# Transformer block: gated convolution, forgetting attention, convolutional feed-forward network, three RMS norms

A Trainium2 kernel in Tile, and a series of changes to it. Each change is traced through the code, then its result is given.

The kernel keeps activations feature-major, and most fp32 products are three TensorE matmuls over a rounded high part and a low remainder of each operand (`mm3`). Weights arrive in the fixed order of `stream`: `chunk` prefetches `AHEAD` entries into three `raw` slots, asserts the expected name, and splits the weight with ScalarE and VectorE. Attention handles 32 units of pair, head and query block: `scores` builds negated scores in PSUM, takes their minimum and exponentiates, `transp` transposes the probabilities, and `attend` multiplies by v, while the remaining projections in `fill` are interleaved. The mixing, `wo`, up and down loops follow, with pools closed and new ones opened between stages, and the last norm is applied in two halves by `fin_out`. Tile orders tile accesses and slot reuse, and `keep` holds matmuls, pinned loads and stores in program order.

## The reference

~~~python
import jax, jax.numpy as jnp
from jax import lax
import numpy as np
D_MODEL = 1024
BATCH = 1
SEQ = 512
DEPTH = 1
CHUNK = 64
CONV_WIDTH = D_MODEL // 2
CONV_GROUPS = 8
CONV_K = 3
ATTN_HEADS = 8
HEAD_DIM = 64
ATTN_WIDTH = ATTN_HEADS * HEAD_DIM
N_BRANCH = 2
Q_BLOCK = 128
FFN_HIDDEN = 2816
FFN_CONV_K = 3
EPS = 1e-6
IN_SPLITS = (CONV_WIDTH, CONV_WIDTH, CONV_WIDTH, ATTN_WIDTH, ATTN_WIDTH, ATTN_WIDTH, ATTN_HEADS, N_BRANCH * D_MODEL)
IN_WIDTH = sum(IN_SPLITS)
kernel_name = "hybrid_gated_conv_fox_convffn"
def rms_norm(x, g):
    x32 = x.astype(jnp.float32)
    y = x32 * lax.rsqrt(jnp.mean(x32 * x32, axis=-1, keepdims=True) + EPS)
    return y.astype(x.dtype) * g
def causal_dwconv(x, w):
    K = w.shape[0]
    S = x.shape[1]
    xp = jnp.pad(x, ((0, 0), (K - 1, 0), (0, 0)))
    y = xp[:, K - 1:K - 1 + S, :] * w[K - 1]
    for k in range(K - 1):
        y = y + xp[:, k:k + S, :] * w[k]
    return y
def forgetting_attention(q, k, v, log_f):
    B, S, H, hd = q.shape
    scale = 1.0 / np.sqrt(hd).astype(np.float32)
    F = jnp.cumsum(log_f, axis=1).transpose(0, 2, 1)
    qh = q.transpose(0, 2, 1, 3).astype(jnp.float32) * scale
    kh = k.transpose(0, 2, 1, 3).astype(jnp.float32)
    vh = v.transpose(0, 2, 1, 3).astype(jnp.float32)
    nb = S // Q_BLOCK
    q_blocks = qh.reshape(B, H, nb, Q_BLOCK, hd).transpose(2, 0, 1, 3, 4)
    fq_blocks = F.reshape(B, H, nb, Q_BLOCK).transpose(2, 0, 1, 3)
    k_pos = jnp.arange(S)
    def one_block(args):
        q_blk, fq_blk, i = args
        q_pos = i * Q_BLOCK + jnp.arange(Q_BLOCK)
        s = jnp.einsum('bhqd,bhkd->bhqk', q_blk, kh) + fq_blk[..., None] - F[:, :, None, :]
        s = jnp.where(k_pos[None, :] <= q_pos[:, None], s, -jnp.inf)
        p = jax.nn.softmax(s, axis=-1)
        return jnp.einsum('bhqk,bhkd->bhqd', p, vh)
    o = lax.map(one_block, (q_blocks, fq_blocks, jnp.arange(nb)))
    o = o.transpose(1, 0, 3, 2, 4).reshape(B, S, H * hd)
    return o.astype(q.dtype)
def setup_inputs(seed: int = 0) -> dict:
    key = jax.random.key(seed)
    ks = jax.random.split(key, 16)
    f32 = jnp.float32
    L = DEPTH
    x = jax.random.normal(ks[0], (BATCH, SEQ, D_MODEL), f32)
    norm_mix_g = 1.0 + 0.02 * jax.random.normal(ks[1], (L, D_MODEL), f32)
    w_in = jax.random.normal(ks[2], (L, D_MODEL, IN_WIDTH), f32) * D_MODEL ** -0.5
    b_f = 2.0 + 0.5 * jax.random.normal(ks[3], (L, ATTN_HEADS), f32)
    b_gate = 0.02 * jax.random.normal(ks[4], (L, N_BRANCH * D_MODEL), f32)
    conv_mix_w = jax.random.normal(ks[5], (L, CONV_K, CONV_WIDTH), f32) * CONV_K ** -0.5
    w_out_conv = jax.random.normal(ks[6], (L, CONV_WIDTH, D_MODEL), f32) * CONV_WIDTH ** -0.5
    w_out_attn = jax.random.normal(ks[7], (L, ATTN_WIDTH, D_MODEL), f32) * ATTN_WIDTH ** -0.5
    w_o = jax.random.normal(ks[8], (L, D_MODEL, D_MODEL), f32) * D_MODEL ** -0.5
    norm_ffn_g = 1.0 + 0.02 * jax.random.normal(ks[9], (L, D_MODEL), f32)
    w_up = jax.random.normal(ks[10], (L, D_MODEL, 2 * FFN_HIDDEN), f32) * D_MODEL ** -0.5
    conv_ffn_w = jax.random.normal(ks[11], (L, FFN_CONV_K, 2 * FFN_HIDDEN), f32) * FFN_CONV_K ** -0.5
    w_down = jax.random.normal(ks[12], (L, FFN_HIDDEN, D_MODEL), f32) * FFN_HIDDEN ** -0.5
    norm_f_g = 1.0 + 0.02 * jax.random.normal(ks[13], (D_MODEL,), f32)
    return {"x": x, "norm_mix_g": norm_mix_g, "w_in": w_in, "b_f": b_f, "b_gate": b_gate,
            "conv_mix_w": conv_mix_w, "w_out_conv": w_out_conv, "w_out_attn": w_out_attn,
            "w_o": w_o, "norm_ffn_g": norm_ffn_g, "w_up": w_up, "conv_ffn_w": conv_ffn_w,
            "w_down": w_down, "norm_f_g": norm_f_g}
def reference(x, norm_mix_g, w_in, b_f, b_gate, conv_mix_w, w_out_conv, w_out_attn,
              w_o, norm_ffn_g, w_up, conv_ffn_w, w_down, norm_f_g):
    B, S, _ = x.shape
    split_idx = list(np.cumsum(IN_SPLITS)[:-1])
    for l in range(DEPTH):
        h = rms_norm(x, norm_mix_g[l])
        proj = h @ w_in[l]
        cb, cc, cin, q, k, v, f_logit, g_logit = jnp.split(proj, split_idx, axis=-1)
        u = causal_dwconv(cc * cin, conv_mix_w[l])
        y_conv = (cb * u) @ w_out_conv[l]
        log_f = jax.nn.log_sigmoid((f_logit + b_f[l]).astype(jnp.float32))
        o = forgetting_attention(q.reshape(B, S, ATTN_HEADS, HEAD_DIM),
                                 k.reshape(B, S, ATTN_HEADS, HEAD_DIM),
                                 v.reshape(B, S, ATTN_HEADS, HEAD_DIM), log_f)
        y_attn = o @ w_out_attn[l]
        gates = jax.nn.sigmoid(g_logit + b_gate[l])
        g_conv, g_attn = jnp.split(gates, 2, axis=-1)
        x = x + (g_conv * y_conv + g_attn * y_attn) @ w_o[l]
        h = rms_norm(x, norm_ffn_g[l])
        up = causal_dwconv(h @ w_up[l], conv_ffn_w[l])
        a, b = jnp.split(up, 2, axis=-1)
        x = x + (jax.nn.silu(a) * b) @ w_down[l]
    return rms_norm(x, norm_f_g)
_drawn_inputs = setup_inputs
def setup_inputs(seed=0):
    import zlib
    import numpy as np
    out = dict(_drawn_inputs(seed))
    spreads = {}
    factors = {'norm_mix_g': 2.673, 'b_gate': 8.0, 'norm_ffn_g': 11.562, 'norm_f_g': 7.506}
    for name, (base, spread) in spreads.items():
        noise = np.random.default_rng([zlib.crc32(name.encode()), seed]).standard_normal(out[name].shape)
        drawn = base * np.exp(spread * noise) if base else spread * noise
        out[name] = __import__('jax').numpy.asarray(drawn.astype(out[name].dtype))
    for name, factor in factors.items():
        out[name] = (out[name] * factor).astype(out[name].dtype)
    return out
~~~

## The kernel

This version passes the check below.

~~~python
from contextlib import ExitStack
import concourse.bass as bass
import concourse.tile as tile
from concourse import mybir
from concourse.masks import make_identity
from concourse._compat import with_exitstack
F32 = mybir.dt.float32
F32R = mybir.dt.float32r
AF = mybir.ActivationFunctionType
ALU = mybir.AluOpType
P = 128
D = 1024
S = 512
KB = D // P
NT = S // P
H = 8
HD = 64
CW = 512
FFN = 2816
NP = FFN // P
EPS = 1e-6
PIN = True
OUT_CUTS = ((0, 1, 0, 0), (1, 3, 0, 1), (6, 8, 1, 1), (3, 5, 0, 0), (5, 6, 0, 0))
AHEAD = 2
NWARM = 10
NPP = 4
NCT = 5
BIG = 1e30
G1, G2, GF, BG, CM, CF, BF = 0, 8, 16, 24, 40, 52, 184
ME, MO = 185, 186
NV = 187
VW = 4 * HD + H
WC = 2 * (S + H)
@with_exitstack
def block_kernel(ctx, tc, xT, vecs, wv, win, wmix, wo, wup, wdn, outT):
    nc = tc.nc
    PSUM = bass.MemoryType.PSUM
    cp = ctx.enter_context(tc.tile_pool(name="cp", bufs=1))
    wp = ctx.enter_context(tc.tile_pool(name="wp", bufs=2))
    ps = ctx.enter_context(tc.tile_pool(name="ps", bufs=1, space=PSUM))
    def keep(ins):
        return tc.keep_in_program_order(ins) if PIN else ins
    def bank(i, name):
        return ps.tile([P, S], F32, tag=f"b{i}", name=name)
    def ring(*ids):
        st = [0]
        def f(name):
            st[0] += 1
            return bank(ids[(st[0] - 1) % len(ids)], name)
        return f
    vec = cp.tile([P, NV], F32, tag="vec", name="vec")
    nc.gpsimd.dma_start(vec, vecs)
    def col(i):
        return vec[:, i : i + 1]
    ident = cp.tile([P, P], F32, tag="ident", name="ident")
    make_identity(nc, ident)
    ones = cp.tile([P, P], F32, tag="ones", name="ones")
    nc.vector.memset(ones, 1.0)
    strip = cp.tile([P, S], F32, tag="strip", name="strip")
    nc.gpsimd.memset(strip, 0.0)
    nc.gpsimd.affine_select(
        out=strip[:, 3 * P :],
        in_=strip[:, 3 * P :],
        compare_op=ALU.is_ge,
        fill=BIG,
        base=0,
        pattern=[[-1, P]],
        channel_multiplier=1,
    )
    tbl = cp.tile([P, 1], F32, tag="tbl", name="tbl")
    nc.scalar.activation(tbl, ones[:, :1], AF.Exp)
    warm = bank(7, "warm")
    for i in range(NWARM):
        keep(nc.tensor.matmul(warm[:, :P], ones, ones, start=True, stop=True))
    def wi(i):
        return (f"in{i}", win[i], D)
    conv_i = [[4 + i, 8 + i, i] for i in range(4)]
    qk_i = [[12 + i, 16 + i] for i in range(4)]
    early = qk_i[0] + qk_i[1]
    late = conv_i[0] + qk_i[2] + conv_i[1] + qk_i[3] + conv_i[2] + conv_i[3] + [20, 28]
    stream = [(f"v{kb}", wv[kb], S + H) for kb in range(KB)]
    stream += [wi(i) for i in early + late]
    for j in range(KB):
        if j:
            stream += [wi(20 + j), wi(28 + j)]
        stream.append((f"mix{j}", wmix[j], D))
    stream += [(f"wo{j}", wo[j], D) for j in range(KB)]
    stream += [(f"up{j}", wup[j], D) for j in range(2 * NP)]
    for j in range(KB):
        for c in range(3):
            a, b = 8 * c * P, min(8 * c + 8, NP) * P
            stream.append((f"dn{j}{c}", wdn[j, :, a:b], b - a))
    raws = []
    def chunk(name, hl=None):
        n0 = chunk.n
        chunk.n += 1
        for k in range(len(raws), min(n0 + AHEAD, len(stream) - 1) + 1):
            nm, src, nc_ = stream[k]
            raw = wp.tile([P, WC], F32, tag="raw", name=f"raw_{nm}", bufs=3)[:, :nc_]
            keep((nc.scalar if k == 0 else nc.sync).dma_start(raw, src))
            raws.append(raw)
        nm, _, ncol = stream[n0]
        assert nm == name, (nm, name)
        raw = raws[n0]
        hi, lo = hl or [
            wp.tile([P, WC], F32R, tag=f"w{x}", name=f"w{x}_{name}", bufs=2)[:, :ncol] for x in "hl"
        ]
        if n0 == 0:
            nc.vector.tensor_copy(hi, raw)
        else:
            nc.scalar.activation(hi, raw, AF.Copy)
        nc.vector.tensor_sub(lo, raw, hi.bitcast(F32))
        return hi, lo
    chunk.n = 0
    def mm3(out, wh, wl, xh, xl, start, stop):
        keep(nc.tensor.matmul(out, wh, xh, start=start, stop=False))
        keep(nc.tensor.matmul(out, wl, xh, start=False, stop=False))
        keep(nc.tensor.matmul(out, wh, xl, start=False, stop=stop))
    ex = cp.tile([P, NT], F32, tag="ex", name="ex")
    nc.gpsimd.memset(ex, -0.5)
    def rstd_col(sums, n, bc, name):
        pc = bank(bc, f"pc_{name}")
        for i, sq in enumerate(sums):
            for t in range(n):
                keep(nc.tensor.matmul(
                    pc[:, t : t + 1], sq[:, t * P : (t + 1) * P], ones[:, 0:1],
                    start=i == 0 and t == 0, stop=i == len(sums) - 1 and t == n - 1,
                ))
        ms = cp.tile([P, NT], F32, tag="ms", name=f"ms_{name}", bufs=2)
        nc.vector.tensor_scalar(ms[:, :n], pc[:, :n], 1.0 / D, EPS, op0=ALU.mult, op1=ALU.add)
        rc = cp.tile([P, NT], F32, tag="rc", name=f"rc_{name}", bufs=2)
        nc.gpsimd.tensor_tensor(rc[:, :n], ms[:, :n], ex[:, :n], op=ALU.pow)
        return rc
    def rstd_bc(rc, n, bb, name):
        pb = bank(bb, f"pb_{name}")
        for t in range(n):
            keep(nc.tensor.matmul(
                pb[:, t * P : (t + 1) * P], rc[:, t : t + 1].to_broadcast([P, P]), ident,
                start=True, stop=True,
            ))
        return pb
    def rstd_sb(pb, name):
        rb = cp.tile([P, S], F32, tag="rb", name=f"rb_{name}")
        nc.scalar.activation(rb, pb, AF.Copy)
        return rb
    ab = ExitStack()
    abp = ab.enter_context(tc.tile_pool(name="abp", bufs=1))
    xgh = abp.tile([P, KB, S], F32R, tag="xgh", name="xgh")
    xgl = abp.tile([P, KB, S], F32R, tag="xgl", name="xgl")
    oth = abp.tile([P, 4, S], F32R, tag="oth", name="oth")
    otl = abp.tile([P, 4, S], F32R, tag="otl", name="otl")
    ych = abp.tile([P, 4, S], F32R, tag="ych", name="ych")
    ycl = abp.tile([P, 4, S], F32R, tag="ycl", name="ycl")
    at = ExitStack()
    ap = at.enter_context(tc.tile_pool(name="ap", bufs=1, side="right"))
    def ct(name):
        return ap.tile([P, S], F32, tag="ct", name=name, bufs=NCT)
    vh = ap.tile([P, NT, 4, 3, HD], F32R, tag="vh", name="vh")
    vl = ap.tile([P, NT, 4, 3, HD], F32R, tag="vl", name="vl")
    for t in (vh, vl):
        nc.gpsimd.memset(t.bitcast(F32)[:, :, :, 1, :], 0.0)
    ssq = cp.tile([P, S], F32, tag="ssq", name="ssq1")
    pa = [bank(t, f"pa{t}") for t in range(NT)]
    pb_ = [bank(4 + t, f"pb{t}") for t in range(NT // 2)]
    pb = [pb_[t // 2][:, (t % 2) * 4 * HD : (t % 2 + 1) * 4 * HD] for t in range(NT)]
    xs2 = None
    for kb in range(KB):
        if kb % 2 == 0:
            xs2 = ap.tile([P, 2, S], F32, tag="qt" if kb < 4 else "ka", name=f"xs{kb}", bufs=2)
        xs = xs2[:, kb % 2, :]
        keep(nc.sync.dma_start(xs, xT[:, kb, :]))
        wh, wl = chunk(f"v{kb}")
        nc.scalar.activation(xgh[:, kb, :], xs, AF.Copy, scale=col(G1 + kb))
        nc.vector.scalar_tensor_tensor(
            xgl[:, kb, :], xs, col(G1 + kb), xgh.bitcast(F32)[:, kb, :], op0=ALU.mult, op1=ALU.subtract
        )
        if kb == 0:
            nc.scalar.activation(ssq, xs, AF.Square)
        else:
            sq = ap.tile([P, S], F32, tag="pp", name=f"sq{kb}", bufs=NPP)
            nc.scalar.activation(sq, xs, AF.Square)
            nc.gpsimd.tensor_add(ssq, ssq, sq)
        def vmm(t, x, w, start, stop):
            xt = x[:, kb, t * P : (t + 1) * P]
            keep(nc.tensor.matmul(pa[t][:, :VW], xt, w[:, :VW], start=start, stop=stop))
            keep(nc.tensor.matmul(
                pb[t], xt, w[:, VW:], start=start and t % 2 == 0, stop=stop and t % 2 == 1
            ))
        trio = ((xgh, wh), (xgh, wl), (xgl, wh))
        if kb == 0:
            for i, (x, w) in enumerate(trio):
                for t in range(NT):
                    vmm(t, x, w, i == 0, False)
        else:
            for t in range(NT):
                for i, (x, w) in enumerate(trio):
                    vmm(t, x, w, False, kb == KB - 1 and i == 2)
                if (kb, t) == (KB - 1, 0):
                    rc1 = rstd_col([ssq], NT, 6, "n1")
    def proj(idx, name, evac, bank):
        st = {}
        def half(i):
            if i == 0:
                st["w"] = chunk(f"in{idx}")
                st["p"] = bank(f"p_{name}")
            wh, wl = st["w"]
            for kb in range(4 * i, 4 * i + 4):
                ks = slice(kb * P, (kb + 1) * P)
                mm3(st["p"], wh[:, ks], wl[:, ks], xgh[:, kb, :], xgl[:, kb, :], kb == 0, kb == KB - 1)
            if i == 1:
                evac(st["p"])
        return [lambda: half(0), lambda: half(1)]
    QB = [ap.tile([P, 2, S], F32R, tag=f"qb{i}", name=f"qb{i}") for i in range(2)]
    KBt = [ap.tile([P, 2, S], F32R, tag=f"kb{i}", name=f"kb{i}") for i in range(2)]
    AUX = (HD, 0)
    for t in (*QB, *KBt):
        tf = t.bitcast(F32)
        nc.gpsimd.memset(tf[HD : HD + 4, 0, :], 1.0)
        nc.gpsimd.memset(tf[:HD, 1, :], 0.0)
        nc.gpsimd.memset(tf[:4, 1, :], 1.0)
    QT, KA = {}, {}
    def put_f(dst, f0):
        keep(nc.sync.dma_start(dst.bitcast(F32), fr[f0 : f0 + H + 1 : H, :].bitcast(F32)))
    def evac_qk(pr, isq, late=None):
        def f(p):
            nm = f"{'q' if isq else 'k'}{pr}"
            t = ct(f"t_{nm}")
            if isq:
                nc.vector.scalar_tensor_tensor(t, p, -(HD ** -0.5), rb1, op0=ALU.mult, op1=ALU.mult)
            else:
                nc.vector.tensor_mul(t, p, rb1)
            a = ap.tile([P, 2, S], F32R, tag="qt" if isq else "ka", name=f"a_{nm}", bufs=2)
            b = (QB if isq else KBt)[pr % 2]
            (QT if isq else KA)[pr] = a
            af = a.bitcast(F32)
            for e in range(2):
                own, other = slice(e * HD, (e + 1) * HD), slice((1 - e) * HD, (2 - e) * HD)
                second = (b[own, e, :], a[other, e, :])
                cp2, lo = second if isq else second[::-1]
                nc.scalar.activation(a[own, e, :], t[own, :], AF.Copy)
                nc.gpsimd.tensor_scalar(cp2, t[own, :], 1.0, 0.0, op0=ALU.mult, op1=ALU.add)
                nc.vector.tensor_sub(lo, t[own, :], af[own, e, :])
                f0 = 2 * pr + e + (0 if not isq else 2 * H)
                r = AUX[e] + (0 if isq else 2)
                aux = (b[r : r + 2, e, :], f0)
                if late is None:
                    put_f(*aux)
                else:
                    late.append(aux)
        return f
    def taps(u, z, w):
        nc.scalar.activation(u, z, AF.Copy, scale=col(w + 2))
        nc.vector.scalar_tensor_tensor(
            u[:, 1:], z[:, : S - 1], col(w + 1), u[:, 1:], op0=ALU.mult, op1=ALU.add
        )
        nc.vector.scalar_tensor_tensor(
            u[:, 2:], z[:, : S - 2], col(w), u[:, 2:], op0=ALU.mult, op1=ALU.add
        )
    cst = {}
    def evac_cc(i):
        def f(p):
            cst[i] = ct(f"cc{i}")
            nc.vector.tensor_mul(cst[i], p, rb1)
        return f
    def evac_cin(i):
        def f(p):
            z, u = ct(f"z{i}"), ct(f"u{i}")
            nc.vector.tensor_mul(z, p, rb1)
            nc.gpsimd.tensor_mul(z, z, cst[i])
            taps(u, z, CM + 3 * i)
            cst[i] = u
        return f
    def evac_cb(i):
        def f(p):
            y = ct(f"y{i}")
            nc.vector.tensor_mul(y, p, rb1)
            nc.gpsimd.tensor_mul(y, y, cst[i])
            nc.scalar.activation(ych[:, i, :], y, AF.Copy)
            nc.vector.tensor_sub(ycl[:, i, :], y, ych.bitcast(F32)[:, i, :])
        return f
    PT, PA = {}, {}
    KR = (HD + 4, P)
    def scores(pr, e, qb):
        n = (qb + 1) * P
        nn = max(n, 256)
        qs = slice(qb * P, (qb + 1) * P)
        s = bank_s(f"s{pr}{e}{qb}")
        keep(nc.tensor.matmul(s[:, :nn], QT[pr][:, e, qs], KA[pr][:, e, :nn], start=True, stop=False))
        keep(nc.tensor.matmul(
            s[:, :nn], QB[pr % 2][: KR[e], e, qs], KBt[pr % 2][: KR[e], e, :nn], start=False, stop=True
        ))
        m = ap.tile([P, 4], F32, tag="m", name=f"m{pr}{e}{qb}", bufs=6)
        nc.vector.tensor_tensor_reduce(
            s[:, :n], s[:, :n], strip[:, S - n :], 1.0, 3.0e38, ALU.add, ALU.min, m[:, 0:1]
        )
        pt = ap.tile([P, S], F32, tag="pp", name=f"pp{pr}{e}{qb}", bufs=NPP)
        nc.scalar.activation(
            pt[:, :n], s[:, :n], AF.Exp, scale=-1.0, bias=m[:, 0:1], accum_out=m[:, 1:2]
        )
        nc.vector.reciprocal(m[:, 2:3], m[:, 1:2])
        nc.gpsimd.tensor_scalar(pt[:, :n], pt[:, :n], m[:, 2:3], 0.0, op0=ALU.mult, op1=ALU.add)
        PA[pr, e, qb] = pt
    def transp(pr, e, qb):
        n = (qb + 1) * P
        half, r = qb // 2, qb % 2
        if r == 0:
            PT[pr, e, half] = [
                ap.tile([P, 2 * half + 2, 2 * P], F32R, tag=f"pt{x}{half}", name=f"pt{x}{pr}{e}{half}", bufs=2) for x in "hl"
            ]
        th, tl = PT[pr, e, half]
        pt = PA.pop((pr, e, qb))
        tp = bank_t(f"tp{pr}{e}{qb}")
        for kb in range(qb + 1):
            ks = slice(kb * P, (kb + 1) * P)
            keep(nc.tensor.transpose(tp[:, ks], pt[:, ks], ident))
        rs = slice(r * P, (r + 1) * P)
        src = tp[:, :n].rearrange("p (a b) -> p a b", b=P)
        nc.scalar.activation(th[:, : qb + 1, rs], src, AF.Copy)
        nc.vector.tensor_sub(tl[:, : qb + 1, rs], src, th.bitcast(F32)[:, : qb + 1, rs])
    def attend(pr, half):
        o = bank(7, f"o{pr}{half}")
        nk = 2 * half + 2
        for e in range(2):
            th, tl = PT.pop((pr, e, half))
            for kb in range(nk):
                cs = slice(P, 2 * P) if kb == nk - 1 else slice(0, 2 * P)
                wh = vh[:, kb, pr, e : e + 2, :].rearrange("p a b -> p (a b)")
                wl = vl[:, kb, pr, e : e + 2, :].rearrange("p a b -> p (a b)")
                mm3(
                    o[:, cs], wh, wl, th[:, kb, cs], tl[:, kb, cs],
                    e == 0 and kb == 0, e == 1 and kb == nk - 1,
                )
        hs = slice(half * 2 * P, (half + 1) * 2 * P)
        nc.scalar.activation(oth[:, pr, hs], o[:, : 2 * P], AF.Copy)
        nc.vector.tensor_sub(otl[:, pr, hs], o[:, : 2 * P], oth.bitcast(F32)[:, pr, hs])
    def run_all(fs):
        for f in fs:
            f()
    fr = ap.tile([4 * H, S], F32R, tag="fr", name="fr")
    zn = ap.tile([P, NT, 4, H], F32, tag="zn", name="zn")
    for t in range(NT):
        src = pa[t][:, 4 * HD : VW].unsqueeze(1).to_broadcast([P, 4, H])
        nc.vector.tensor_scalar_mul(zn[:, t], src, rc1[:, t : t + 1])
    def forget():
        n = 4 * H
        bf, me, mo = vec[:n, BF : BF + 1], vec[:n, ME : ME + 1], vec[:n, MO : MO + 1]
        z, e, o = ct("fz")[:n, :], ct("fe")[:n, :], ct("fo")[:n, :]
        nc.scalar.activation(e, pz[:n, :], AF.Abs, bias=bf)
        nc.scalar.activation(e, e, AF.Exp, scale=-1.0)
        nc.scalar.activation(e, e, AF.Ln, bias=1.0)
        nc.vector.tensor_scalar(z, pz[:n, :], bf, 0.0, op0=ALU.add, op1=ALU.min)
        nc.vector.tensor_sub(z, z, e)
        nc.gpsimd.memset(o, 1.0)
        nc.vector.tensor_tensor_scan(e, o, z, 0.0, op0=ALU.mult, op1=ALU.add)
        hi = ap.tile([n, S], F32R, tag="ct", name="fh", bufs=NCT)
        nc.scalar.activation(hi, e, AF.Copy)
        nc.vector.tensor_sub(e, e, hi.bitcast(F32))
        nc.vector.tensor_scalar_mul(e, e, mo)
        nc.vector.scalar_tensor_tensor(fr, hi.bitcast(F32), me, e, op0=ALU.mult, op1=ALU.add)
    def evac_v(g, t):
        p = (pa, pb)[g][t]
        src = p[:, : 4 * HD].rearrange("p (a b c) -> p a b c", a=2, b=2)
        pr = slice(2 * g, 2 * g + 2)
        for e in range(2):
            nc.scalar.activation(vh[:, t, pr, 2 * e, :], src[:, :, e, :], AF.Copy, scale=rc1[:, t : t + 1])
            nc.vector.scalar_tensor_tensor(
                vl[:, t, pr, 2 * e, :], src[:, :, e, :], rc1[:, t : t + 1],
                vh.bitcast(F32)[:, t, pr, 2 * e, :], op0=ALU.mult, op1=ALU.subtract,
            )
    for t in (0, 1):
        evac_v(1, t)
    for t in range(NT):
        evac_v(0, t)
    for t in (2, 3):
        evac_v(1, t)
    aux0 = []
    f0, f1 = proj(12, "q0", evac_qk(0, True, aux0), ring(7))
    f0()
    rb1 = rstd_sb(rstd_bc(rc1, NT, 6, "n1"), "n1")
    f1()
    f0, f1 = proj(16, "k0", evac_qk(0, False, aux0), ring(6))
    pz = bank(4, "pz")
    for t in range(NT):
        keep(nc.tensor.transpose(
            pz[: 4 * H, t * P : (t + 1) * P], zn[:, t].rearrange("p a b -> p (a b)"), ident
        ))
    f0()
    forget()
    f1()
    for a in aux0:
        put_f(*a)
    run_all(proj(13, "q1", evac_qk(1, True), ring(0)))
    run_all(proj(17, "k1", evac_qk(1, False), ring(1)))
    acc, bank_s, bank_t = ring(0, 1, 2), ring(3, 4), ring(5, 6)
    fill = []
    gp = []
    for idx in late:
        kind, i = divmod(idx, 4)
        if idx >= 20:
            ev = gp.append
        else:
            ev = (evac_cb(i), evac_cc(i), evac_cin(i), evac_qk(i, True), evac_qk(i, False))[kind]
        fill += proj(idx, f"in{idx}", ev, acc)
    units = [(pr, e, qb) for pr in range(4) for hf in range(2) for qb in (2 * hf, 2 * hf + 1) for e in range(2)]
    LT, LA = 3, 5
    n = len(units)
    for i in range(n + LA):
        if i < n:
            scores(*units[i])
        take = 1 if i < n + LA - 1 else len(fill)
        for _ in range(min(take, len(fill))):
            fill.pop(0)()
        if 0 <= i - LT < n:
            transp(*units[i - LT])
        if 0 <= i - LA < n:
            pr, e, qb = units[i - LA]
            if e == 1 and qb % 2 == 1:
                attend(pr, qb // 2)
    at.close()
    acc = ring(3, 4, 5, 6, 0, 1, 2, 7)
    xp = ctx.enter_context(tc.tile_pool(name="xp", bufs=1, side="right"))
    x1 = xp.tile([P, KB, S], F32, tag="x1", name="x1")
    x1h = xp.tile([P, KB, S], F32R, tag="x1h", name="x1h")
    x1l = xp.tile([P, KB, S], F32R, tag="x1l", name="x1l")
    mg = ExitStack()
    mp = mg.enter_context(tc.tile_pool(name="mp", bufs=1))
    mh = mp.tile([P, KB, S], F32R, tag="mh", name="mh")
    ml = mp.tile([P, KB, S], F32R, tag="ml", name="ml")
    def mt(name):
        return mp.tile([P, S], F32, tag="mt", name=name, bufs=6)
    def evac_gate(idx, dst):
        def f(p):
            g = mt(f"g{idx}")
            nc.vector.tensor_mul(g, p, rb1)
            nc.scalar.activation(g, g, AF.Sigmoid, bias=col(BG + idx))
            dst.append(g)
        return f
    for j in range(KB):
        gs = []
        if j == 0:
            evac_gate(0, gs)(gp[0])
            evac_gate(8, gs)(gp[1])
        else:
            run_all(proj(20 + j, f"ga{j}", evac_gate(j, gs), acc))
            run_all(proj(28 + j, f"gb{j}", evac_gate(8 + j, gs), acc))
        wh, wl = chunk(f"mix{j}")
        yc, ya = acc(f"yc{j}"), acc(f"ya{j}")
        for pp, hh, ll, o in ((yc, ych, ycl, 0), (ya, oth, otl, 4)):
            for k in range(4):
                ks = slice((o + k) * P, (o + k + 1) * P)
                mm3(pp, wh[:, ks], wl[:, ks], hh[:, k, :], ll[:, k, :], k == 0, k == 3)
        a, b = gs
        nc.vector.tensor_mul(a, a, yc)
        nc.vector.tensor_mul(b, b, ya)
        nc.gpsimd.tensor_add(a, a, b)
        nc.scalar.activation(mh[:, j, :], a, AF.Copy)
        nc.vector.tensor_sub(ml[:, j, :], a, mh.bitcast(F32)[:, j, :])
    ssq2 = cp.tile([P, S], F32, tag="ssq", name="ssq2", bufs=1)
    def square_into(ssq, x, first, pool, name):
        if first:
            nc.scalar.activation(ssq, x, AF.Square)
        else:
            sq = pool.tile([P, S], F32, tag="sq", name=name, bufs=2)
            nc.scalar.activation(sq, x, AF.Square)
            nc.gpsimd.tensor_add(ssq, ssq, sq)
    def lead(names, xh, xl, mid=None, late=None):
        w = [chunk(n) for n in names]
        p = [acc(f"p_{n}") for n in names]
        def part(i, kbs):
            for kb in kbs:
                ks = slice(kb * P, (kb + 1) * P)
                mm3(p[i], w[i][0][:, ks], w[i][1][:, ks], xh[:, kb, :], xl[:, kb, :], kb == 0, kb == KB - 1)
        part(0, range(KB - 1))
        if mid is not None:
            mid()
        part(1, range(4))
        part(0, (KB - 1,))
        part(1, range(4, KB))
        if late is not None:
            late()
        return p
    def block(name, xh, xl):
        wh, wl = chunk(name)
        q = acc(f"p_{name}")
        for kb in range(KB):
            ks = slice(kb * P, (kb + 1) * P)
            mm3(q, wh[:, ks], wl[:, ks], xh[:, kb, :], xl[:, kb, :], kb == 0, kb == KB - 1)
        return q
    po = None
    for j in range(KB):
        if j == 0:
            po = lead(["wo0", "wo1"], mh, ml)
        p = po[j] if j < 2 else block(f"wo{j}", mh, ml)
        xr = mt(f"xr{j}")
        nc.gpsimd.dma_start(xr, xT[:, j, :])
        nc.vector.tensor_add(x1[:, j, :], p, xr)
        nc.scalar.activation(x1h[:, j, :], x1[:, j, :], AF.Copy, scale=col(G2 + j))
        nc.vector.scalar_tensor_tensor(
            x1l[:, j, :], x1[:, j, :], col(G2 + j), x1h.bitcast(F32)[:, j, :],
            op0=ALU.mult, op1=ALU.subtract,
        )
        square_into(ssq2, x1[:, j, :], j == 0, mp, f"sq2_{j}")
    mg.close()
    ab.close()
    fp = ctx.enter_context(tc.tile_pool(name="fp", bufs=1))
    gh = fp.tile([P, NP, S], F32R, tag="gh", name="gh")
    gl = fp.tile([P, NP, S], F32R, tag="gl", name="gl")
    acc = ring(*range(6))
    rb2 = None
    for j in range(NP):
        uu = []
        if j == 0:
            nrm = {}
            def mid():
                nrm["c"] = rstd_col([ssq2], NT, 6, "n2")
            def late():
                nrm["b"] = rstd_sb(rstd_bc(nrm["c"], NT, 7, "n2"), "n2")
            pu = lead(["up0", "up1"], x1h, x1l, mid, late)
            rb2 = nrm["b"]
        for s_ in range(2):
            p = pu[s_] if j == 0 else block(f"up{2 * j + s_}", x1h, x1l)
            z = fp.tile([P, S], F32, tag="fz", name=f"fz{j}{s_}", bufs=3)
            nc.vector.tensor_mul(z, p, rb2)
            u = fp.tile([P, S], F32, tag="fu", name=f"fu{j}{s_}", bufs=4)
            taps(u, z, CF + 3 * (2 * j + s_))
            uu.append(u)
        a, b = uu
        nc.scalar.activation(a, a, AF.Silu)
        nc.gpsimd.tensor_mul(a, a, b)
        nc.scalar.activation(gh[:, j, :], a, AF.Copy)
        nc.vector.tensor_sub(gl[:, j, :], a, gh.bitcast(F32)[:, j, :])
    ssq3 = cp.tile([P, S], F32, tag="ssq", name="ssq3")
    def down(j, c, extra=False):
        k0 = 8 * c
        nk = min(8, NP - k0)
        hl = None
        if extra:
            hl = [fp.tile([P, D], F32R, tag=f"wx{x}", name=f"wx{x}")[:, : nk * P] for x in "hl"]
        wh, wl = chunk(f"dn{j}{c}", hl)
        def f(p, ts, a=0, b=8):
            for k in range(a, min(b, nk)):
                ks = slice(k * P, (k + 1) * P)
                kb = k0 + k
                mm3(p, wh[:, ks], wl[:, ks], gh[:, kb, ts], gl[:, kb, ts], kb == 0, kb == NP - 1)
        return f
    full = slice(0, S)
    for j in range(KB - 1):
        p = bank(j % 4, f"pd{j}")
        for c in range(3):
            down(j, c)(p, full)
        nc.vector.tensor_add(x1[:, j, :], p, x1[:, j, :])
        square_into(ssq3, x1[:, j, :], j == 0, fp, f"sq3_{j}")
        nc.scalar.activation(x1[:, j, :], x1[:, j, :], AF.Copy, scale=col(GF + j))
    j = KB - 1
    halves = [slice(0, S // 2), slice(S // 2, S)]
    ph = [bank(3, "pdA")[:, : S // 2], bank(4, "pdB")[:, : S // 2]]
    def fin_sum(i):
        hs = halves[i]
        x7 = x1[:, j, hs]
        nc.vector.tensor_add(x7, ph[i], x7)
        sq = fp.tile([P, S], F32, tag="sq", name=f"sq3_7{i}", bufs=2)[:, : S // 2]
        nc.scalar.activation(sq, x7, AF.Square)
        nc.scalar.activation(x7, x7, AF.Copy, scale=col(GF + j))
        return sq
    def fin_col(i, sq):
        return rstd_col([ssq3[:, halves[i]], sq], 2, 5 + i, f"n3{i}")
    def fin_out(i, rc):
        hs = halves[i]
        pb = rstd_bc(rc, 2, i, f"n3{i}")[:, : S // 2]
        rb = fp.tile([P, S // 2], F32, tag="rb3", name=f"rb3{i}")
        nc.scalar.activation(rb, rstd_bc(rc, 2, (2, 7)[i], f"n3p{i}")[:, : S // 2], AF.Copy)
        for a, b, eng, q in OUT_CUTS:
            y = x1[:, a:b, hs]
            r = (pb, rb)[eng].unsqueeze(1).to_broadcast([P, b - a, S // 2])
            (nc.vector, nc.gpsimd)[eng].tensor_mul(y, y, r)
            keep((nc.sync, nc.scalar)[q].dma_start(outT[:, a:b, hs], y))
    d0, d1, d2 = down(j, 0, True), down(j, 1), down(j, 2)
    for d in (d0, d1, d2):
        d(ph[0], halves[0])
    sqA = fin_sum(0)
    d0(ph[1], halves[1])
    rcA = fin_col(0, sqA)
    d1(ph[1], halves[1], 0, 4)
    fin_out(0, rcA)
    d1(ph[1], halves[1], 4, 8)
    d2(ph[1], halves[1])
    fin_out(1, fin_col(1, fin_sum(1)))
_INS = ["xT", "vecs", "wv", "win", "wmix", "wo", "wup", "wdn"]
_OUTS = [((P, KB, S), "float32")]
def _layout(i):
    import numpy as np
    i = {k: np.asarray(v) for k, v in i.items()}
    f = np.float32
    def cols(v):
        return v.reshape(-1, P).T
    def taps(w):
        return w.reshape(3, -1, P).transpose(2, 1, 0)
    def blocks(w):
        k, n = w.shape
        return w.reshape(k // P, P, n // P, P).transpose(2, 1, 0, 3).reshape(n // P, P, k)
    x = i["x"][0]
    wi = i["w_in"][0]
    vecs = np.zeros((P, NV), f)
    vecs[:, G1 : G1 + 8] = cols(i["norm_mix_g"][0])
    vecs[:, G2 : G2 + 8] = cols(i["norm_ffn_g"][0])
    vecs[:, GF : GF + 8] = cols(i["norm_f_g"])
    vecs[:, BG : BG + 16] = cols(i["b_gate"][0])
    vecs[:, CM : CM + 12] = taps(i["conv_mix_w"][0]).reshape(P, 12)
    cf = taps(i["conv_ffn_w"][0])
    cf = np.stack([cf[:, :NP], cf[:, NP:]], axis=2)
    vecs[:, CF : CF + 132] = cf.reshape(P, 132)
    for g, (me, mo) in enumerate(((1, 0), (0, 1), (-1, 0), (0, -1))):
        vecs[g * H : (g + 1) * H, BF] = i["b_f"][0]
        vecs[g * H : (g + 1) * H, ME] = me
        vecs[g * H : (g + 1) * H, MO] = mo
    wqk = wi[:, 3 * CW : 3 * CW + 2 * S]
    wvv = wi[:, 3 * CW + 2 * S : 3 * CW + 3 * S]
    o = 3 * CW + 3 * S
    wf = wi[:, o : o + H]
    win = np.concatenate([blocks(wi[:, : 3 * CW]), blocks(wqk), blocks(wi[:, o + H :])])
    wv = np.concatenate([wvv[:, : 4 * HD], wf, wvv[:, 4 * HD :]], axis=1).reshape(KB, P, S + H)
    wmix = np.concatenate([i["w_out_conv"][0], i["w_out_attn"][0]], axis=0)
    wup = blocks(i["w_up"][0])
    wup = np.stack([wup[:NP], wup[NP:]], axis=1).reshape(2 * NP, P, D)
    return {
        "xT": x.T.reshape(KB, P, S).transpose(1, 0, 2),
        "vecs": vecs,
        "wv": wv,
        "win": win,
        "wmix": blocks(wmix),
        "wo": blocks(i["w_o"][0]),
        "wup": wup,
        "wdn": blocks(i["w_down"][0]),
    }
def kernel(**inputs):
    import numpy as _np
    import concourse.bacc as _bacc
    import concourse.tile as _tile
    from concourse import mybir as _mybir
    from concourse.bass_utils import run_bass_kernel_spmd as _run
    laid = _layout(inputs)
    nc = _bacc.Bacc("TRN2", target_bir_lowering=False, num_devices=1)
    arrays, args = {}, []
    for name in _INS:
        a = _np.ascontiguousarray(laid[name])
        arrays[f"in_{name}_dram"] = a
        args.append(nc.dram_tensor(f"in_{name}_dram", a.shape, _mybir.dt.from_np(a.dtype), kind="ExternalInput").ap())
    for i, (shape, dtype) in enumerate(_OUTS):
        dt = _mybir.dt.from_np(_np.dtype(dtype))
        args.append(nc.dram_tensor(f"out_{i}_dram", shape, dt, kind="ExternalOutput").ap())
    with _tile.TileContext(nc) as tc:
        block_kernel(tc, *args)
    r = _run(nc, [arrays], core_ids=[0])
    got = r.results[0]["out_0_dram"]
    return _np.ascontiguousarray(got.transpose(1, 0, 2).reshape(D, S).T).reshape(1, S, D)
~~~

## The check

Each version is built for the chip and then run in the instruction-level simulator with its race detector on. The run must end, and the outputs must be finite and agree with the reference within bounds. A version can fail by a data race (a PSUM bank conflict among them), a semaphore race, a deadlock, NaN or inf, wrong values, a read of memory that it has not written, or a refusal by the build. The simulator fills memory that was never written with NaN and refuses most reads of bytes that still belong to an earlier tile. Tile gives a tile its slot at its first write; tiles of one tag take their slots in the order in which the code first writes them, while other ready work may be reordered; a deadlock over slots is found when the kernel is built.

## Change 1, to the kernel above

~~~diff
--- before.py
+++ after.py
@@ -20,7 +20,7 @@
 NP = FFN // P
 EPS = 1e-6
 PIN = True
-OUT_CUTS = ((0, 1, 0, 0), (1, 3, 0, 1), (6, 8, 1, 1), (3, 5, 0, 0), (5, 6, 0, 0))
+OUT_CUTS = ((0, 1, 0, 0), (5, 6, 1, 1), (1, 3, 0, 0), (6, 8, 1, 1), (3, 5, 0, 0))
 AHEAD = 2
 NWARM = 10
 NPP = 4
@@ -212,15 +212,13 @@
         return [lambda: half(0), lambda: half(1)]
     QB = [ap.tile([P, 2, S], F32R, tag=f"qb{i}", name=f"qb{i}") for i in range(2)]
     KBt = [ap.tile([P, 2, S], F32R, tag=f"kb{i}", name=f"kb{i}") for i in range(2)]
-    AUX = (HD, 0)
     for t in (*QB, *KBt):
-        tf = t.bitcast(F32)
-        nc.gpsimd.memset(tf[HD : HD + 4, 0, :], 1.0)
-        nc.gpsimd.memset(tf[:HD, 1, :], 0.0)
-        nc.gpsimd.memset(tf[:4, 1, :], 1.0)
+        nc.gpsimd.memset(t.bitcast(F32)[HD : HD + 4, :, :], 1.0)
     QT, KA = {}, {}
+    def mv(dst, src):
+        keep(nc.sync.dma_start(dst.bitcast(F32), src.bitcast(F32)))
     def put_f(dst, f0):
-        keep(nc.sync.dma_start(dst.bitcast(F32), fr[f0 : f0 + H + 1 : H, :].bitcast(F32)))
+        mv(dst, fr[f0 : f0 + H + 1 : H, :])
     def evac_qk(pr, isq, late=None):
         def f(p):
             nm = f"{'q' if isq else 'k'}{pr}"
@@ -229,19 +227,21 @@
                 nc.vector.scalar_tensor_tensor(t, p, -(HD ** -0.5), rb1, op0=ALU.mult, op1=ALU.mult)
             else:
                 nc.vector.tensor_mul(t, p, rb1)
+            hi = ap.tile([P, S], F32R, tag="qkh", name=f"h_{nm}", bufs=1)
+            lo = ap.tile([P, S], F32R, tag="qkl", name=f"l_{nm}", bufs=1)
+            nc.scalar.activation(hi, t, AF.Copy)
+            nc.vector.tensor_sub(lo, t, hi.bitcast(F32))
             a = ap.tile([P, 2, S], F32R, tag="qt" if isq else "ka", name=f"a_{nm}", bufs=2)
             b = (QB if isq else KBt)[pr % 2]
             (QT if isq else KA)[pr] = a
-            af = a.bitcast(F32)
             for e in range(2):
-                own, other = slice(e * HD, (e + 1) * HD), slice((1 - e) * HD, (2 - e) * HD)
-                second = (b[own, e, :], a[other, e, :])
-                cp2, lo = second if isq else second[::-1]
-                nc.scalar.activation(a[own, e, :], t[own, :], AF.Copy)
-                nc.gpsimd.tensor_scalar(cp2, t[own, :], 1.0, 0.0, op0=ALU.mult, op1=ALU.add)
-                nc.vector.tensor_sub(lo, t[own, :], af[own, e, :])
-                f0 = 2 * pr + e + (0 if not isq else 2 * H)
-                r = AUX[e] + (0 if isq else 2)
+                hs = slice(e * HD, (e + 1) * HD)
+                mv(a[:HD, e, :], hi[hs, :])
+                mv(a[HD:, e, :], (lo if isq else hi)[hs, :])
+                mv(b[:HD, e, :], (hi if isq else lo)[hs, :])
+                h = 2 * pr + e
+                f0 = h + (2 * H if isq else 0)
+                r = HD + (0 if isq else 2)
                 aux = (b[r : r + 2, e, :], f0)
                 if late is None:
                     put_f(*aux)
@@ -287,7 +287,7 @@
         s = bank_s(f"s{pr}{e}{qb}")
         keep(nc.tensor.matmul(s[:, :nn], QT[pr][:, e, qs], KA[pr][:, e, :nn], start=True, stop=False))
         keep(nc.tensor.matmul(
-            s[:, :nn], QB[pr % 2][: KR[e], e, qs], KBt[pr % 2][: KR[e], e, :nn], start=False, stop=True
+            s[:, :nn], QB[pr % 2][: HD + 4, e, qs], KBt[pr % 2][: HD + 4, e, :nn], start=False, stop=True
         ))
         m = ap.tile([P, 4], F32, tag="m", name=f"m{pr}{e}{qb}", bufs=6)
         nc.vector.tensor_tensor_reduce(
@@ -564,15 +564,12 @@
         return sq
     def fin_col(i, sq):
         return rstd_col([ssq3[:, halves[i]], sq], 2, 5 + i, f"n3{i}")
-    def fin_out(i, rc):
+    def fin_out(i, dg):
         hs = halves[i]
-        pb = rstd_bc(rc, 2, i, f"n3{i}")[:, : S // 2]
-        rb = fp.tile([P, S // 2], F32, tag="rb3", name=f"rb3{i}")
-        nc.scalar.activation(rb, rstd_bc(rc, 2, (2, 7)[i], f"n3p{i}")[:, : S // 2], AF.Copy)
+        pb = rstd_bc(dg, 2, 0 + i, f"n3{i}")[:, : S // 2]
         for a, b, eng, q in OUT_CUTS:
             y = x1[:, a:b, hs]
-            r = (pb, rb)[eng].unsqueeze(1).to_broadcast([P, b - a, S // 2])
-            (nc.vector, nc.gpsimd)[eng].tensor_mul(y, y, r)
+            (nc.vector, nc.gpsimd)[eng].tensor_mul(y, y, pb.unsqueeze(1).to_broadcast([P, b - a, S // 2]))
             keep((nc.sync, nc.scalar)[q].dma_start(outT[:, a:b, hs], y))
     d0, d1, d2 = down(j, 0, True), down(j, 1), down(j, 2)
     for d in (d0, d1, d2):
~~~

`evac_qk` now splits into full `hi` and `lo` tiles and places the pieces by DMA at one layout for both heads, while `fin_out` uses `pb` for every entry of a reordered `OUT_CUTS`. Two things are to be checked: whether rows up to `HD + 4` of `QB` and `KBt` carry all second-matmul terms for both heads, and whether each engine in `fin_out` can read `pb` where it lies.

`nc.gpsimd.memset(t.bitcast(F32)[HD : HD + 4, :, :], 1.0)` sets rows 64 to 67 for both heads. `mv` fills `b[:HD, e, :]`, rows 0 to 63, with q high in `QB` and k low in `KBt`. `put_f` then replaces two rows from `r`: 64 and 65 for q, 66 and 67 for k, so each pair of `fr` rows meets ones on the other side. In `a`, q high and q low both meet k high. All 68 rows that `scores` reads are written, and the two matmuls hold all three products and the forget terms.

`pb` comes from `rstd_bc`, which returns `bank(bb, f"pb_{name}")`, a tile of the pool `ps` opened with `space=PSUM`. In `fin_out(0, rcA)` the first entry, `(0, 1, 0, 0)`, selects `nc.vector`, which may read PSUM. The second, `(5, 6, 1, 1)`, selects `nc.gpsimd` and still passes `pb` as the second input. The Trainium skill's page "PSUM — Partial Sum Buffer" states that GpSimd has no PSUM access and that the verifier rejects such an operand. This multiply cannot be built.

Verdict: the build refuses it.

Result: the version was refused by the build.

~~~text
ValueError: I-5619 (InstTensorTensor): ins[1], tensor 'pb_n30_5614', is in PSUM, which the Pool engine (nc.gpsimd) cannot read or write, and the compiler refuses it. Issue this instruction on nc.vector or nc.scalar, or give it a tensor in SBUF
  line 649, in kernel: block_kernel(tc, *args)
  line 581, in block_kernel: fin_out(0, rcA)
  line 572, in fin_out: (nc.vector, nc.gpsimd)[eng].tensor_mul(y, y, pb.unsqueeze(1).to_broadcast([P, b - a, S // 2]))
~~~

## Change 2, to the kernel above

~~~diff
--- before.py
+++ after.py
@@ -20,7 +20,7 @@
 NP = FFN // P
 EPS = 1e-6
 PIN = True
-OUT_CUTS = ((0, 1, 0, 0), (1, 3, 0, 1), (6, 8, 1, 1), (3, 5, 0, 0), (5, 6, 0, 0))
+OUT_CUTS = ((0, 1, 0, 0), (5, 6, 1, 1), (1, 3, 0, 0), (6, 8, 1, 1), (3, 5, 0, 0))
 AHEAD = 2
 NWARM = 10
 NPP = 4
~~~

The entries of `OUT_CUTS` are reordered, and some column blocks of the output move to another engine or another DMA queue. Two things are to be checked: whether the cuts still cover all eight blocks of `x1` exactly once with an operand that the chosen engine can read, and whether the stores pinned by `keep` on the two queues can all proceed in the new order.

The new entries name blocks 0, 5, 1 to 2, 6 to 7 and 3 to 4: 1 + 1 + 2 + 2 + 2 = 8 blocks, each once. The third field indexes both `(pb, rb)[eng]` and `(nc.vector, nc.gpsimd)[eng]`. Entries with 0 give `nc.vector` the PSUM tile `pb` against `y` in SBUF, a single PSUM input. Entries `(5, 6, 1, 1)` and `(6, 8, 1, 1)` give `nc.gpsimd` the tile `rb` of pool `fp`, an SBUF copy that ScalarE makes from another bank, 2 or 7. No GpSimd multiply touches PSUM.

In each half, `keep` orders the stores as blocks 0, 1 to 2, 3 to 4 on `nc.sync` and 5, 6 to 7 on `nc.scalar`. Each store waits for the multiply one line above it, and each multiply waits for `pb` or `rb`, written by earlier lines. The single slot `rb3` passes to the second half once two GpSimd multiplies have read it, and those wait for no store. The stores write disjoint parts of `outT`. Every wait points backwards in the code, so both queues drain.

Verdict: it passes the check.

Result: the version passed the check.

## Change 3, to the kernel above

This one passes the check and is taken as given; later changes start from it.

~~~diff
--- before.py
+++ after.py
@@ -229,6 +229,10 @@
                 nc.vector.scalar_tensor_tensor(t, p, -(HD ** -0.5), rb1, op0=ALU.mult, op1=ALU.mult)
             else:
                 nc.vector.tensor_mul(t, p, rb1)
+            hi = ap.tile([P, S], F32R, tag="qkh", name=f"h_{nm}", bufs=1)
+            lo = ap.tile([P, S], F32R, tag="qkl", name=f"l_{nm}", bufs=1)
+            nc.scalar.activation(hi, t, AF.Copy)
+            nc.vector.tensor_sub(lo, t, hi.bitcast(F32))
             a = ap.tile([P, 2, S], F32R, tag="qt" if isq else "ka", name=f"a_{nm}", bufs=2)
             b = (QB if isq else KBt)[pr % 2]
             (QT if isq else KA)[pr] = a
~~~

## Change 4, on top of change 3

~~~diff
--- before.py
+++ after.py
@@ -20,7 +20,7 @@
 NP = FFN // P
 EPS = 1e-6
 PIN = True
-OUT_CUTS = ((0, 1, 0, 0), (1, 3, 0, 1), (6, 8, 1, 1), (3, 5, 0, 0), (5, 6, 0, 0))
+OUT_CUTS = ((0, 1, 0, 0), (5, 6, 1, 1), (1, 3, 0, 0), (6, 8, 1, 1), (3, 5, 0, 0))
 AHEAD = 2
 NWARM = 10
 NPP = 4
@@ -212,15 +212,13 @@
         return [lambda: half(0), lambda: half(1)]
     QB = [ap.tile([P, 2, S], F32R, tag=f"qb{i}", name=f"qb{i}") for i in range(2)]
     KBt = [ap.tile([P, 2, S], F32R, tag=f"kb{i}", name=f"kb{i}") for i in range(2)]
-    AUX = (HD, 0)
     for t in (*QB, *KBt):
-        tf = t.bitcast(F32)
-        nc.gpsimd.memset(tf[HD : HD + 4, 0, :], 1.0)
-        nc.gpsimd.memset(tf[:HD, 1, :], 0.0)
-        nc.gpsimd.memset(tf[:4, 1, :], 1.0)
+        nc.gpsimd.memset(t.bitcast(F32)[HD : HD + 4, :, :], 1.0)
     QT, KA = {}, {}
+    def mv(dst, src):
+        keep(nc.sync.dma_start(dst.bitcast(F32), src.bitcast(F32)))
     def put_f(dst, f0):
-        keep(nc.sync.dma_start(dst.bitcast(F32), fr[f0 : f0 + H + 1 : H, :].bitcast(F32)))
+        mv(dst, fr[f0 : f0 + H + 1 : H, :])
     def evac_qk(pr, isq, late=None):
         def f(p):
             nm = f"{'q' if isq else 'k'}{pr}"
@@ -236,16 +234,14 @@
             a = ap.tile([P, 2, S], F32R, tag="qt" if isq else "ka", name=f"a_{nm}", bufs=2)
             b = (QB if isq else KBt)[pr % 2]
             (QT if isq else KA)[pr] = a
-            af = a.bitcast(F32)
             for e in range(2):
-                own, other = slice(e * HD, (e + 1) * HD), slice((1 - e) * HD, (2 - e) * HD)
-                second = (b[own, e, :], a[other, e, :])
-                cp2, lo = second if isq else second[::-1]
-                nc.scalar.activation(a[own, e, :], t[own, :], AF.Copy)
-                nc.gpsimd.tensor_scalar(cp2, t[own, :], 1.0, 0.0, op0=ALU.mult, op1=ALU.add)
-                nc.vector.tensor_sub(lo, t[own, :], af[own, e, :])
-                f0 = 2 * pr + e + (0 if not isq else 2 * H)
-                r = AUX[e] + (0 if isq else 2)
+                hs = slice(e * HD, (e + 1) * HD)
+                mv(a[:HD, e, :], hi[hs, :])
+                mv(a[HD:, e, :], (lo if isq else hi)[hs, :])
+                mv(b[:HD, e, :], (hi if isq else lo)[hs, :])
+                h = 2 * pr + e
+                f0 = h + (2 * H if isq else 0)
+                r = HD + (0 if isq else 2)
                 aux = (b[r : r + 2, e, :], f0)
                 if late is None:
                     put_f(*aux)
@@ -283,7 +279,6 @@
             nc.vector.tensor_sub(ycl[:, i, :], y, ych.bitcast(F32)[:, i, :])
         return f
     PT, PA = {}, {}
-    KR = (HD + 4, P)
     def scores(pr, e, qb):
         n = (qb + 1) * P
         nn = max(n, 256)
@@ -291,7 +286,7 @@
         s = bank_s(f"s{pr}{e}{qb}")
         keep(nc.tensor.matmul(s[:, :nn], QT[pr][:, e, qs], KA[pr][:, e, :nn], start=True, stop=False))
         keep(nc.tensor.matmul(
-            s[:, :nn], QB[pr % 2][: KR[e], e, qs], KBt[pr % 2][: KR[e], e, :nn], start=False, stop=True
+            s[:, :nn], QB[pr % 2][: HD + 4, e, qs], KBt[pr % 2][: HD + 4, e, :nn], start=False, stop=True
         ))
         m = ap.tile([P, 4], F32, tag="m", name=f"m{pr}{e}{qb}", bufs=6)
         nc.vector.tensor_tensor_reduce(
@@ -568,15 +563,12 @@
         return sq
     def fin_col(i, sq):
         return rstd_col([ssq3[:, halves[i]], sq], 2, 5 + i, f"n3{i}")
-    def fin_out(i, rc):
+    def fin_out(i, dg):
         hs = halves[i]
-        pb = rstd_bc(rc, 2, i, f"n3{i}")[:, : S // 2]
-        rb = fp.tile([P, S // 2], F32, tag="rb3", name=f"rb3{i}")
-        nc.scalar.activation(rb, rstd_bc(rc, 2, (2, 7)[i], f"n3p{i}")[:, : S // 2], AF.Copy)
+        pb = rstd_bc(dg, 2, 0 + i, f"n3{i}")[:, : S // 2]
         for a, b, eng, q in OUT_CUTS:
             y = x1[:, a:b, hs]
-            r = (pb, rb)[eng].unsqueeze(1).to_broadcast([P, b - a, S // 2])
-            (nc.vector, nc.gpsimd)[eng].tensor_mul(y, y, r)
+            (nc.vector, nc.gpsimd)[eng].tensor_mul(y, y, pb.unsqueeze(1).to_broadcast([P, b - a, S // 2]))
             keep((nc.sync, nc.scalar)[q].dma_start(outT[:, a:b, hs], y))
     d0, d1, d2 = down(j, 0, True), down(j, 1), down(j, 2)
     for d in (d0, d1, d2):
~~~

The per-head copies in `evac_qk` give way to DMA moves from `hi` and `lo`, with the auxiliary rows at `HD` for both heads, and `fin_out` drops `rb` under a reordered `OUT_CUTS`. Two things are to be checked: whether every engine that `fin_out` selects can take `pb` as an operand, and whether all rows of `QB` and `KBt` read by `scores` are written with matching terms.

`fin_out` takes `pb` from `rstd_bc`, whose result is `bank(bb, f"pb_{name}")`, a tile of `ps`, the pool opened with `space=PSUM`. The version it starts from chose the operand with `(pb, rb)[eng]`; now every entry passes `pb`. `fin_out(0, rcA)` is traced after `d1(ph[1], halves[1], 0, 4)`. Its first entry, `(0, 1, 0, 0)`, uses `nc.vector`, which can read PSUM. Its second entry, `(5, 6, 1, 1)`, has `eng` equal to 1, so `nc.gpsimd` must multiply `y` by `pb`. The Trainium skill's page "PSUM — Partial Sum Buffer" rules this out: GpSimd has no PSUM port, and the verifier rejects the operand. The build ends at this multiply.

The other place holds. Rows 0 to 63 of `b` receive q high in `QB` and k low in `KBt` through `mv`. Rows 64 to 67 start as ones for both heads. `r` places two `fr` rows at 64 for q and at 66 for k, so each meets ones. `: HD + 4` reads exactly these 68 rows, and each product has its partner.

Verdict: the build refuses it.

Result: the version was refused by the build.

~~~text
ValueError: I-5619 (InstTensorTensor): ins[1], tensor 'pb_n30_5614', is in PSUM, which the Pool engine (nc.gpsimd) cannot read or write, and the compiler refuses it. Issue this instruction on nc.vector or nc.scalar, or give it a tensor in SBUF
  line 648, in kernel: block_kernel(tc, *args)
  line 580, in block_kernel: fin_out(0, rcA)
  line 571, in fin_out: (nc.vector, nc.gpsimd)[eng].tensor_mul(y, y, pb.unsqueeze(1).to_broadcast([P, b - a, S // 2]))
~~~
